# A change to a kernel

A Trainium2 kernel in Tile. Each change is traced through the code before it is run; then its result is given, and at the end why.

## The inputs

From the reference program:

~~~python
D_MODEL = 1024
BATCH = 1
SEQ = 512
DEPTH = 2
DEC_BATCH = 8
DEC_SEQ = 1
PAST_LEN = 4096
PAGE_SIZE = 128
N_AB = (DEPTH + 1) // 2
N_C = DEPTH // 2
D_S5 = D_MODEL // 2
S5_GROUP = 16
S5_GROUPS = D_S5 // S5_GROUP
S5_STATE = 64
D_HG = D_MODEL // 2
HG_DK = 128
HG_HEADS = D_HG // HG_DK
HG_DV = D_HG // HG_HEADS
HG_CHUNK = 16
D_AB_IN = D_S5 + 4 * D_HG
D_CONF = D_MODEL
CONF_W = 31
N_MEM = 256
X_HEADS = 4
X_HEAD_DIM = D_MODEL // X_HEADS
D_FF = ((8 * D_MODEL // 3 + 127) // 128) * 128
FFN_W = 3
EPS = 1e-6
N_NORMS = 7
NG_MIX_PRE, NG_MIX_POST, NG_X_PRE, NG_X_POST, NG_FFN_PRE, NG_FFN_POST, NG_MEM = range(N_NORMS)
kernel_name = 'hybrid_s5_hgrn2_conformer_decoder_step'
~~~

The reference program's inputs, by name, type and shape:

~~~text
x_prompt: float32 [1, 512, 1024]
x_sample: float32 [8, 1, 1024]
cache_mem_k: float32 [2, 8, 256, 4, 256]
cache_mem_v: float32 [2, 8, 256, 4, 256]
state_s5_re: float32 [1, 8, 32, 64]
state_s5_im: float32 [1, 8, 32, 64]
state_hgrn: float32 [1, 8, 4, 128, 128]
state_conf: float32 [1, 8, 30, 1024]
state_ffn: float32 [2, 8, 2, 2816]
mem_prompt: float32 [1, 256, 1024]
norm_gains: float32 [2, 7, 1024]
w_ab_in: float32 [1, 1024, 2560]
w_ab_out: float32 [1, 1024, 1024]
s5_lambda_re: float32 [1, 32, 64]
s5_lambda_im: float32 [1, 32, 64]
s5_b_re: float32 [1, 32, 64, 16]
s5_b_im: float32 [1, 32, 64, 16]
s5_c_re: float32 [1, 32, 16, 64]
s5_c_im: float32 [1, 32, 16, 64]
s5_d: float32 [1, 512]
s5_log_dt: float32 [1, 32]
s5_w_glu: float32 [1, 512, 512]
s5_b_glu: float32 [1, 512]
hg_lb_logits: float32 [1, 512]
hg_gnorm: float32 [1, 512]
w_conf_in: float32 [1, 1024, 2048]
conf_dw: float32 [1, 31, 1024]
conf_dw_b: float32 [1, 1024]
conf_ln_g: float32 [1, 1024]
conf_ln_b: float32 [1, 1024]
w_conf_out: float32 [1, 1024, 1024]
w_xq: float32 [2, 1024, 1024]
w_xk: float32 [2, 1024, 1024]
w_xv: float32 [2, 1024, 1024]
w_xo: float32 [2, 1024, 1024]
w_ffn_in: float32 [2, 1024, 5632]
ffn_dw: float32 [2, 3, 2816]
ffn_dw_b: float32 [2, 2816]
w_ffn_out: float32 [2, 2816, 1024]
~~~

## The kernel

This version passes the check below. Parts that the changes do not touch are left out, as marked.

~~~python
import math
from contextlib import ExitStack
import numpy as np
import concourse.bass as bass
import concourse.tile as tile
from concourse import mybir
F32 = mybir.dt.float32
F32R = mybir.dt.float32r
I32 = mybir.dt.int32
AF = mybir.ActivationFunctionType
ALU = mybir.AluOpType
AX = mybir.AxisListType
PSUM = bass.MemoryType.PSUM
DRAM = bass.MemoryType.DRAM
P = 128
D = 1024
KC = D // P
LP = 512
NB = 8
NT = LP + NB
# ... lines 21 to 26 left out
RF = ()
RC = ()
CUT0 = (2, 1)
CUTC = (2, 1)
CUTQ = (0, 1)
CUTF = (2, 1)
GW = (10, 11, 12, 13, 14)
HGRN = (('t', 0), ('L', (0, 1, 2, 3)), 0, ('L', (0, 1, 2, 3)), ('s', 0), ('t', 1), ('q', 0), 1, ('L', (0, 1, 2, 3)), ('s', 1), 2, ('q', 1), ('L', (0, 1, 2, 3)), ('t', 2), ('s', 2), ('q', 2), ('L', (0, 1, 2, 3)), ('L', (0, 1, 2, 3)), ('M',), ('o', 0), ('t', 3), ('L', (0, 1, 2, 3)), ('s', 3), ('q', 3), ('K', 0), 3, ('V', 0), ('K', 1), ('K', 2), ('V', 1), ('o', 2), ('N', 0), ('N', 1), 4, ('K', 3), ('V', 2), 5, ('V', 3), ('N', 2), ('N', 3), ('R',))
MEMN = (-1, -1, -1, -1)
MEMG = ((0, 1, 2, 3), ())
CPAIR = (1, 3)
NE = "VG"
# ... lines 39 to 46 stand in the diff
ATT = 'p0 p1 s7 t0 m0 p2 t1 b0 b1 v0 b2 b3 p3 t2 b4 b5 t3 b6 b7 f0 v1'
DIRECT1 = 4
POOL_X = (3, 6, 7)
NPART = 6
DEPTH = 2
NM = 256
XH = 4
NFF = 22
QUARTERS = ((0, 6), (6, 12), (12, 17), (17, 22))
CW = 31
EPS = 1e-6
NG = 32
TS5 = 8
NK5 = LP // TS5
U5 = NK5 + 2 * NB
H5 = NK5 + NB
# ... lines 63 to 65 left out
def _cols(n):
    a = _col[0]
    _col[0] += n
    return a
PC_G = _cols(DEPTH * 7 * KC)
PC_D = _cols(4)
PC_BG = _cols(4)
PC_LB = _cols(4)
PC_GN = _cols(4)
PC_CW = _cols(CW * KC)
PC_CB = _cols(KC)
PC_LG = _cols(KC)
PC_LNB = _cols(KC)
PC_FW = _cols(DEPTH * 3 * NFF)
PC_FB = _cols(DEPTH * NFF)
# ... lines 81 to 87 stand in the diff
NSLAB = 21
def trunk(ctx, tc, I, O, dbg=None):
    nc = tc.nc
    V, A, G, T = nc.vector, nc.scalar, nc.gpsimd, nc.tensor
    const = ctx.enter_context(tc.tile_pool(name="const", bufs=1))
    xres = ctx.enter_context(tc.tile_pool(name="xres", bufs=1))
    slabs = ctx.enter_context(tc.tile_pool(name="slabs", bufs=NSLAB))
    wpool = ctx.enter_context(tc.tile_pool(name="wpool", bufs=3))
    small = ctx.enter_context(tc.tile_pool(name="small", bufs=4))
    psA = ctx.enter_context(tc.tile_pool(name="psA", bufs=3, space=PSUM))
    psB = ctx.enter_context(tc.tile_pool(name="psB", bufs=2, space=PSUM))
    def slab(name, dt=F32, n=NT):
        return slabs.tile([P, n], dt, tag="slab", name=name)
# ... lines 101 to 104 left out
    def pa(name):
        return psA.tile([P, 1024], F32, tag="pa", name=name)
    def pb(name):
        return psB.tile([P, 512], F32, tag="pb", name=name)
    def act(out, in_, f, **kw):
        A.activation(out, in_, f, **kw)
    def preload(f, src):
        t = small.tile([P, 1], F32, tag="tab", name="tab", bufs=1)
        act(t, src[:, 0:1], f, scale=0.0, bias=eps)
    def tt(e, out, a, b, op):
        e.tensor_tensor(out, a, b, op=op)
    def stt(out, in0, s, in1, op0, op1):
        V.scalar_tensor_tensor(out, in0, s, in1, op0=op0, op1=op1)
    def ts(e, out, in0, s1, s2, op0, op1=None):
        if op1 is None:
            e.tensor_scalar(out, in0, s1, None, op0=op0)
        else:
            e.tensor_scalar(out, in0, s1, s2, op0=op0, op1=op1)
    MUL, ADD, SUB = ALU.mult, ALU.add, ALU.subtract
# ... lines 124 to 132 left out
    tmask = cst[:, 393:401]
    qmask = cst[:, 401:409]
    sign = cst[:, 409:410]
    xt = xres.tile([P, KC, NT], F32, name="x")
    x = [xt[:, c] for c in range(KC)]
# ... lines 138 to 140 left out
    def pcol(base, c):
        return par[:, base + c:base + c + 1]
    def raw_w(src, nk=KC, n=P):
        raw = wpool.tile([P, nk, n], F32, tag="wraw", name="wraw", bufs=3)
        nc.sync.dma_start(raw, src)
        return raw
    def load_w(src, lo_eng=None, nk=KC, n=P, pool=None):
        raw = wpool.tile([P, nk, n], F32, tag="wraw", name="wraw", bufs=3)
        nc.sync.dma_start(raw, src)
        hi, lo = [], []
        step = nk if pool else (nk + 1) // 2
        for k0 in range(0, nk, step):
            m = min(step, nk - k0)
# ... lines 154 to 158 left out
            act(h, raw[:, k0:k0 + m], AF.Copy)
            tt(lo_eng or V, w, raw[:, k0:k0 + m], f32(h), SUB)
# ... lines 161 to 163 left out
    def mm(ps, w, acts, hvs=(0, 1), last=True, first=True):
        wh, wl = w
        n = len(acts)
        for k, (hi, lo) in enumerate(acts):
            for i, (a, b) in enumerate(((wh, hi), (wh, lo), (wl, hi))):
                for hv in hvs:
                    o, _, m = HALVES[hv]
                    T.matmul(ps[:, o:o + m], a[k], b[hv],
# ... lines 172 to 174 left out
    def project_first(acts, ws, raw=(), nrm=None, cut=0):
        pss = [pa("pf") for _ in ws]
        if nrm is not None:
            nrm.gather()
        for part in (slice(0, 2), slice(2, None)):
# ... lines 180 to 187 left out
        for i in raw:
            t = slab("raw")
# ... lines 190 to 192 left out
    def column_sums(accs, hv, issued=None):
        m = HALVES[hv][2]
        b = pb("pcs")
# ... lines 196 to 200 left out
    def rstd(accs, n, hv, y, s_, issued=None):
        y, s_ = halves(y)[hv], halves(s_)[hv]
        rstd_of(column_sums(accs, hv, issued), n, y, s_)
    def rstd_of(ps, n, y, s_):
        act(y, ps, AF.Abs_reciprocal_sqrt, scale=1.0 / n, bias=eps)
        act(s_, y, AF.Square, scale=math.sqrt(0.5 / n))
        stt(s_, ps, n * EPS, s_, ADD, MUL)
        V.scalar_tensor_tensor(y, s_, 1.5, y, op0=SUB, op1=MUL, reverse0=True)
# ... lines 209 to 229 left out
    def half_split(src, g, name, hv, lo_eng=None):
# ... lines 231 to 238 left out
    def split(src, g, name, lo_eng=None):
# ... lines 240 to 263 left out
    def out_proj(w_of, acts, l, kind, nxt, first=(), part=None, also={}):
        s = Sum(KC)
        part = part or {}
        ys = [part[n] if n in part else slab("y") for n in range(KC)]
# ... lines 268 to 280 left out
        for n in range(KC - TAIL):
            ps = first[n] if n < len(first) else mm(pa("po"), load(n), inputs(n))
            sq = slab("sqy")
            evac(n, ps, sq, ys[n], slice(0, NT))
# ... lines 285 to 288 left out
    def tail(ns, ys, s, load, inputs, evac, nxt):
        ws = [load(n) for n in ns]
        sqs = [slab("sqy") for _ in ns]
        for hv in range(2):
            _, c0, m = HALVES[hv]
            for i, n in enumerate(ns):
                ps = mm(pa("pt"), ws[i], inputs(n), (hv,))
                evac(n, ps, sqs[i], ys[n], slice(c0, c0 + m))
# ... lines 297 to 302 left out
    class Boundary:
# ... lines 304 to 307 left out
        def half(self, hv, ys, s):
            if hv == 0:
                self.rp, self.rs = slab("rstd"), slab("rs")
            _, c0, m = HALVES[hv]
            cs = slice(c0, c0 + m)
            for c in POOL_X:
                act(ys[c][:, cs], ys[c][:, cs], AF.Copy, scale=self.gains[c])
# ... lines 315 to 347 left out
    def mixer0(nxt):
        nc.sync.dma_start(par[:, :PC_D], I["par"][:, :PC_D])
        wu = []
        def load_x(c, n, hv):
            _, c0, m = HALVES[hv]
            nc.sync.dma_start(xt[:, c:c + n, c0:c0 + m], I["xT"][:, c:c + n, c0:c0 + m])
        for step in START:
            if isinstance(step, int):
                wu.append(load_w(I["w_ab_in"][step]))
            else:
                load_x(*step)
        nc.sync.dma_start(cst, I["cst"])
        nc.sync.dma_start(par[:, PC_D:], I["par"][:, PC_D:])
        nrm = Norm(0, G_MIX_PRE)
        xs = nrm.xs
        for hv in range(2):
            for c in range(KC):
                nrm.piece(c, hv)
        def perm(ap):
            return ap.rearrange("p (s k) -> p k s", s=TS5)
        def nat(ap):
            return ap.rearrange("p (k s) -> p k s", s=TS5)
        ya = [None] * 4
        yb = [None] * 4
        with ExitStack() as es:
# ... lines 373 to 383 stand in the diff
            PW = s5.tile([P, 2, 9, 16], F32, name="PW")
# ... lines 385 to 391 stand in the diff
            cm2 = s5.tile([P, 4, 16], F32, name="cm2")
            def cmul(e, o_r, o_i, a_r, a_i, b_r, b_i, t1, t2):
                tt(e, t1, a_r, b_r, MUL)
                tt(e, t2, a_i, b_i, MUL)
                tt(e, o_r, t1, t2, SUB)
                tt(e, t1, a_r, b_i, MUL)
                tt(e, t2, a_i, b_r, MUL)
                tt(e, o_i, t1, t2, ADD)
            def powers(W):
                for n in (1, 2, 4):
                    bc = [W[:, i, n, :][:, None, :].to_broadcast([P, n, 16]) for i in range(2)]
# ... lines 403 to 405 left out
            ei_ = s5.tile([P, 16], I32, name="expi")
            def exp_vec(out, a, n, r_, y):
                ts(V, r_, a, -87.0, 88.0, ALU.max, ALU.min)
                ts(V, n, r_, 1.0 / math.log(2.0), 12582912.0, MUL, ADD)
                ts(V, n, n, -12582912.0, None, ADD)
                stt(r_, n, -0.693359375, r_, MUL, ADD)
                stt(r_, n, 2.12194440e-4, r_, MUL, ADD)
                ts(V, y, r_, 1.0 / math.factorial(8), 1.0 / math.factorial(7), MUL, ADD)
                tt(V, y, y, r_, MUL)
                for k in range(6, 0, -1):
                    stt(y, y, 1.0 / math.factorial(k), r_, ADD, MUL)
                ts(V, n, n, 127.0, 8388608.0, ADD, MUL)
                V.tensor_copy(ei_, n)
                stt(out, y, 1.0, ei_.bitcast(F32), ADD, MUL)
            def s5_powers():
                lr, li, ldt = sp[:, S_LR:S_LR + 16], sp[:, S_LI:S_LI + 16], sp[:, S_DT:S_DT + 16]
                dt, mag, th, n, q, z, den, w = pt_
                exp_vec(dt, ldt, n, q, z)
                tt(V, w, lr, dt, MUL)
                exp_vec(mag, w, n, q, z)
                tt(V, th, li, dt, MUL)
                big = 12582912.0
                ts(V, n, th, 1.0 / (2 * math.pi), big, MUL, ADD)
                ts(V, n, n, -big, None, ADD)
                c1 = float(np.float32(6.28125))
                c2 = float(np.float32(2 * math.pi - c1))
                c3 = float(np.float32(2 * math.pi - c1 - c2))
                stt(th, n, -c1, th, MUL, ADD)
                stt(th, n, -c2, th, MUL, ADD)
                stt(th, n, -c3, th, MUL, ADD)
                pi_f = float(np.nextafter(np.float32(math.pi), np.float32(0)))
                ts(V, th, th, pi_f, -pi_f, ALU.min, ALU.max)
                ts(V, n, th, -1.0, None, MUL)
                tt(V, n, n, th, ALU.max)
                ts(V, n, n, -1.0, math.pi / 2, MUL, ADD)
                act(q, th, AF.Sin)
                act(z, n, AF.Sin)
                G.memset(PW[:, 0, 0, :], 1.0)
                G.memset(PW[:, 1, 0, :], 0.0)
                G.memset(PA[:, 0, 0, :], 1.0)
                G.memset(PA[:, 1, 0, :], 0.0)
                ar, ai = PW[:, 0, 1, :], PW[:, 1, 1, :]
                tt(V, ar, mag, z, MUL)
                tt(V, ai, mag, q, MUL)
                tt(V, den, lr, lr, MUL)
                tt(V, w, li, li, MUL)
                tt(V, den, den, w, ADD)
                V.reciprocal(den, den)
                ts(V, w, ar, -1.0, None, ADD)
                tt(V, q, w, lr, MUL)
                tt(V, z, ai, li, MUL)
                tt(V, q, q, z, ADD)
                tt(V, q, q, den, MUL)
                tt(V, z, ai, lr, MUL)
                tt(V, w, w, li, MUL)
                tt(V, z, z, w, SUB)
                tt(V, z, z, den, MUL)
                er = q[:, :, None].to_broadcast([P, 16, 16])
                ei = z[:, :, None].to_broadcast([P, 16, 16])
                def v(o):
                    return sp[:, o:o + 256].rearrange("p (j c) -> p j c", c=16)
                b1 = s5.tile([P, 16, 16], F32, tag="sop", name="b1", bufs=NSOP)
                b2 = s5.tile([P, 16, 16], F32, tag="sop", name="b2", bufs=NSOP)
                cmul(V, BB[:, 0], BB[:, 1], er, ei, v(S_BR), v(S_BI), b1, b2)
                powers(PW)
                for i in range(2):
# ... lines 472 to 488 stand in the diff
                full = [P, 8, 16, 8]
                pr = [PR[:, i, js, :][:, :, None, :].to_broadcast(full) for i in range(2)]
                bb = [BB[:, i, js, :][:, :, :, None].to_broadcast(full) for i in range(2)]
                t = sop([P, 8, 16, 8], "tX")
                tt(V, X[0], pr[0], bb[0], MUL)
                tt(V, t, pr[1], bb[1], MUL)
                tt(V, X[0], X[0], t, SUB)
                tt(V, X[1], pr[0], bb[1], MUL)
                tt(V, t, pr[1], bb[0], MUL)
                tt(V, X[1], X[1], t, ADD)
                M = [sop([P, 8, P], f"M{i}") for i in range(2)]
                for i in range(2):
                    ps = pa("pM")
# ... lines 502 to 568 stand in the diff
                for i in range(2):
                    ps = pa("pS")
                    pv = ps.rearrange("p (b n) -> p b n", b=2)[:, :, :4 * H5].rearrange(
                        "p b (j n) -> p b j n", n=H5)
                    for j in range(8):
                        for g2 in range(2):
                            T.matmul(pv[g2 * 64:g2 * 64 + 64, j // 4, j % 4, :],
                                     M[i][:, j, g2 * 64:g2 * 64 + 64], Us[hf, 2 * j + g2][:, 0:H5],
                                     start=True, stop=True)
                    for b in range(2):
                        j0 = hf * 8 + b * 4
                        dst = W[:, i].rearrange("p q (j b) -> p j b q", b=8)[:, j0:j0 + 4]
                        src = pv[:, b, :, NB:].rearrange("p j (b q) -> p j b q", q=8)
                        if i:
                            V.tensor_copy(dst, src)
                        else:
                            act(dst, src, AF.Copy)
                        act(Ws[:, i, j0:j0 + 4, :], pv[:, b, :, 0:NB], AF.Copy)
            def s5_scan():
                Wv = W.rearrange("p i q (j b) -> p i q j b", b=8)
# ... lines 589 to 592 left out
                nai = s5.tile([P, 16], F32, name="nai")
                ts(V, nai, a8i, -1.0, None, MUL)
                t1 = s5.tile([P, 2, 16, 8], F32, name="t1")
                t2 = s5.tile([P, 2, 16, 8], F32, name="t2")
                for q in range(1, 8):
                    hp = Wv[:, :, q - 1]
                    tt(V, t1, hp, a8r[:, None, :, None].to_broadcast(f4), MUL)
                    tt(V, t2[:, 0], hp[:, 1], nai[:, :, None].to_broadcast(f3), MUL)
                    tt(V, t2[:, 1], hp[:, 0], a8i[:, :, None].to_broadcast(f3), MUL)
                    tt(V, t1, t1, Wv[:, :, q], ADD)
                    tt(V, Wv[:, :, q], t1, t2, ADD)
                B = s5.tile([P, 2, 9, 16], F32, name="Bs")
                G.memset(B[:, :, 0, :], 0.0)
                V.tensor_copy(B[:, :, 1, :], Wv[:, :, 7, :, 0])
                b8r, b8i = PA[:, 0, 8, :], PA[:, 1, 8, :]
                nbi = s5.tile([P, 16], F32, name="nbi")
                ts(V, nbi, b8i, -1.0, None, MUL)
                for b in range(1, 8):
                    hp = B[:, :, b, :]
                    tt(V, t1[:, :, :, 0], hp, b8r[:, None, :].to_broadcast([P, 2, 16]), MUL)
                    tt(V, t2[:, 0, :, 0], hp[:, 1], nbi, MUL)
                    tt(V, t2[:, 1, :, 0], hp[:, 0], b8i, MUL)
                    tt(V, t1[:, :, :, 0], t1[:, :, :, 0], Wv[:, :, 7, :, b], ADD)
                    tt(V, B[:, :, b + 1, :], t1[:, :, :, 0], t2[:, :, :, 0], ADD)
                nc.sync.dma_start(O["p_s5"], B[:, :, 8, :])
                f7 = [P, 7, 8, 8]
                Hsts = []
                for hf in range(2):
                    js = slice(hf * 8, hf * 8 + 8)
                    Hs = sop([P, 2, 8, H5], "Hs")
# ... lines 623 to 643 stand in the diff
                a1 = [PW[:, i, 1, :][:, :, None].to_broadcast([P, 16, 8]) for i in range(2)]
                sh = s5.tile([P, 2, 16, NB], F32, name="shs")
# ... lines 646 to 675 stand in the diff
            def s5_split(z):
                t = s5.tile([P, 2, NT], F32R, tag="sop", name="zsp", bufs=NSOP)
                act(t[:, 0], z, AF.Copy)
                tt(V, t[:, 1], z, f32(t[:, 0]), SUB)
                zsp.append((halves(t[:, 0]), halves(t[:, 1])))
            def s5_glu(n):
                ps = mm(pa("pg"), load_w(I["w_glu"][n], nk=4), zsp)
                g = zs[n]
                act(ps, ps, AF.Sigmoid, bias=pcol(PC_BG, n))
                tt(V, g, g, ps, MUL)
                ya[n] = [], []
                for hv in range(2):
                    hi, lo = xslab("yah", hv), xslab("yal", hv)
                    gp = perm(g[:, :LP])[:, hv * 32:hv * 32 + 32]
                    act(nat(hi[:, :256]), gp, AF.Copy)
                    if hv:
                        act(hi[:, 256:], g[:, LP:], AF.Copy)
                    tt(V, nat(lo[:, :256]), gp, nat(f32(hi[:, :256])), SUB)
                    if hv:
                        tt(V, lo[:, 256:], g[:, LP:], f32(hi[:, 256:]), SUB)
                    ya[n][0].append(hi)
                    ya[n][1].append(lo)
            lbt = const.tile([P, 4, 4], F32, name="lbt")
            def lower_bound():
                lg = par[:, PC_LB:PC_LB + 4]
                m_, e_, lb, om = (lbt[:, i] for i in range(4))
                ts(V, m_, lg, 1.0, None, MUL)
                tt(V, e_, lg, m_, SUB)
# ... lines 704 to 706 left out
                tt(V, lb, e_, e_, SUB)
                ts(V, om, lb, -1.0, 1.0, MUL, ADD)
            hz = {}
            def block(h, i):
                ps = mm(pa("ph"), load_w(I["w_ab_in"][4 + 4 * i + h], G if 4 * h + i in GW else V), xs)
                z = slab(("hq", "hf", "hv", "hg")[i])
                tt(V, z, ps, r, MUL)
                if i == 0:
                    act(z, z, AF.Silu)
                elif i != 2:
                    act(z, z, AF.Sigmoid)
                if i == 1:
                    ts(G, z, z, lbt[:, 3, h:h + 1], lbt[:, 2, h:h + 1], MUL, ADD)
                hz.setdefault(h, {})[i] = z
            todo = [(h, i) for h in range(HH) for i in range(4)]
# ... lines 722 to 727 stand in the diff
                in_u(pu[n])
            s5_powers()
            lower_bound()
            in_u(mm(pa("pu"), load_w(I["w_ab_in"][3]), xs))
# ... lines 732 to 745 stand in the diff
                s5_out(c)
            for z in zs:
                s5_split(z)
            for n in range(4):
                s5_glu(n)
        with ExitStack() as es:
            hg = es.enter_context(tc.tile_pool(name="hg", bufs=1))
            mk = hg.tile([P, 4, P], I32, name="mk")
            nc.sync.dma_start(mk, I["hmask"])
            def hslab(name):
                return hg.tile([P, LP], F32, tag="hsl", name=name, bufs=14)
            def ch(c):
                return slice(c * P, (c + 1) * P)
# ... lines 759 to 761 left out
            def prepare(h):
                q, f, v, og = (hz[h][i] for i in range(4))
                S0[h] = hg.tile([P, NB, P], F32, tag="S0", name="S0", bufs=2)
                nc.sync.dma_start(S0[h], I["hgS"][:, h])
                k[h] = hg.tile([P, NT], F32, tag="hk", name="hk", bufs=4)
                ts(G, k[h], f, -1.0, 1.0, MUL, ADD)
                pt = pb("pvt")
                for c in range(4):
                    T.transpose(pt[:, ch(c)], v[:, ch(c)], ident)
# ... lines 771 to 777 left out
                ps = pb("pat")
                scores(h, ps, q)
                tt(V, v4(att[h]), v4(ps), ident[:, None, :].to_broadcast([P, 4, P]), MUL)
            def scores(h, ps, qq):
                for c in range(4):
                    T.matmul(ps[:, ch(c)], k[h][:, ch(c)], qq[:, ch(c)], start=True, stop=True)
            sv = {}
            def s_turn(h):
                q, f, v, og = (hz[h][i] for i in range(4))
                pst = pb("pst")
                T.transpose(pst[0:NB, 0:P], v[:, LP:NT], ident)
                T.transpose(pst[0:NB, P:2 * P], k[h][:, LP:NT], ident)
# ... lines 790 to 792 left out
                for b in range(NB):
                    act(vd[:, b], vs[:, 0], AF.Copy, scale=bmask[0:NB, b:b + 1])
                sv[h] = vs, vd
            def s_state(h):
                f, (vs, vd) = hz[h][1], sv[h]
                pv = pa("pvs")
                for j in range(2):
                    T.matmul(pv[:, j * 512:j * 512 + 512], vs[:, 1], vd[:, 4 * j:4 * j + 4, :],
                             start=True, stop=True)
                for b in range(NB):
                    stt(S0[h][:, b, :], S0[h][:, b, :], f[:, LP + b:LP + b + 1], pv[:, b * P:(b + 1) * P],
                        MUL, ADD)
                nc.sync.dma_start(O["s_hgrn"][:, h], S0[h])
            def s_query(h):
                if h % 2 == 0:
                    sv["pq"] = pa("phs")
                o = 32 * (h % 2)
                for j in range(2):
                    T.matmul(sv["pq"][o:o + 32, j * 512:j * 512 + 512], hz[h][0][:, NT - 32:NT],
# ... lines 812 to 815 left out
                tt(V, m, sv["pq"][0:64].rearrange("p (b n) -> p b n", b=NB),
                   qmask[0:64, :, None].to_broadcast([64, NB, P]), MUL)
                os_ = hg.tile([64, P], F32, tag="vs", name="os", bufs=2)
                V.tensor_reduce(os_, m.rearrange("p b n -> p n b"), axis=AX.X, op=ADD)
                sv["os"] = os_
            def s_out(h):
                pst = pb("pst")
                T.transpose(pst[:, 0:64], sv["os"], ident[0:64, 0:64])
                for i in range(2):
                    act(hz[h + i][0][:, LP:], pst[:, 32 * i + 24:32 * i + 32], AF.Copy)
            def levels(hs):
                fo = 0
                far = {}
                for lev in range(7):
                    hh = 1 << lev
                    nb = LP // (2 * hh)
                    for i, h in enumerate(hs):
                        if lev < 3:
                            ps = pb("pat")
                            scores(h, ps, Q[h])
                        elif lev == 3:
                            if i % 2 == 0:
                                pfar = pa("pfar")
                            far[h] = ps = pfar[:, i % 2 * 512:i % 2 * 512 + 512]
                            scores(h, ps, Q[h])
                        else:
                            ps = far[h]
                            for c in range(4):
                                for s0 in range(0, P, 2 * hh):
                                    a = c * P + s0
                                    T.matmul(ps[s0:s0 + hh, a + hh:a + 2 * hh], k[h][:, a:a + hh],
                                             Q[h][:, a + hh:a + 2 * hh], start=True, stop=True, tile_position=(0, s0))
                        if lev < 3:
                            V.copy_predicated(v4(att[h]), mk[:, lev][:, None, :].to_broadcast([P, 4, P]), v4(ps))
                        elif lev == 6:
                            V.copy_predicated(v4(att[h]), mk[:, 3][:, None, :].to_broadcast([P, 4, P]), v4(ps))
# ... lines 852 to 877 left out
            def values(h):
                S = St[h]
                po = pb("pho")
# ... lines 881 to 932 left out
    def mixer1(bd, nxt, kvp, hs, mem):
        nrm, xs = bd.nrm, bd.nrm.xs
        l = 1
        with ExitStack() as es:
            cf = es.enter_context(tc.tile_pool(name="cf", bufs=1))
            cw = par[:, PC_CW:PC_CW + CW * KC].rearrange("p (c j) -> p c j", j=CW)
            us, cs = [], [None] * KC
# ... lines 940 to 952 left out
                c = cs[n] = cf.tile([P, NT], F32, tag="cc", name="cc", bufs=KC)
# ... lines 954 to 1053 left out
    def mem_rstd(acc):
        pm = pb("pms")
        T.matmul(pm[:, :NM], ones, acc[:, :NM], start=True, stop=True)
        y, s_ = slab("mr", n=NM), slab("ms", n=NM)
        act(y, pm[:, :NM], AF.Abs_reciprocal_sqrt, scale=1.0 / D, bias=eps)
        act(s_, y, AF.Square, scale=math.sqrt(0.5 / D))
        stt(s_, pm[:, :NM], D * EPS, s_, ADD, MUL)
        ms = const.tile([P, NM], F32, name="mrs")
        V.scalar_tensor_tensor(ms, s_, 1.5, y, op0=SUB, op1=MUL, reverse0=True)
        mrs.append(ms)
    def mem_piece(l, i, mt, out, pool=None):
        c = 2 * i
        m2 = mt.rearrange("p (c n) -> p c n", c=2)
        tt(G if i in MEMG[l] else V, m2, m2, mrs[0][:, None, :].to_broadcast([P, 2, NM]), MUL)
# ... lines 1068 to 1074 left out
        for j in range(2):
            ci = slice(j * NM, (j + 1) * NM)
# ... lines 1077 to 1110 left out
    def memory_v(l, m, kvp, out):
        out += [kvp.tile([P, 2, D], F32R, tag=t, name=t) for t in ("Vh", "Vl")]
        Vh, Vl = out
        for nh in range(2):
            ps = pa("pvv")
            for kp in range(4):
                src = I["w_xv"][l, nh, kp]
# ... lines 1118 to 1139 left out
    def attention(bd, l, kv, ap, nxt, spare=None):
# ... lines 1141 to 1174 left out
        def s_softmax():
# ... lines 1176 to 1179 left out
            p = ap.tile([P, NM], F32, tag="sp", name="sp")
# ... lines 1181 to 1187 left out
            for bq in range(2):
                pms.append([])
                for mt_ in range(2):
# ... lines 1191 to 1196 left out
                    src = pt[:, mt_ * P:mt_ * P + P].rearrange("p (i n) -> p n i", n=32)
# ... lines 1198 to 1211 left out
        def s_finish(pso):
            o = ap.tile([P, NM], F32, tag="sp", name="so")
# ... lines 1214 to 1217 left out
            for h in range(XH):
                for dc in range(2):
                    src = pt[:, dc * P + 32 * h:dc * P + 32 * h + NB]
# ... lines 1221 to 1242 left out
        def p_turn(p, PTh, PTl, half):
# ... lines 1244 to 1249 left out
            pv = pt.rearrange("p (a n) -> p a n", n=P)
# ... lines 1251 to 1306 left out
    def ffn(bd, l, groups, extra, nxt, also=None):
        nrm, xs = bd.nrm, bd.nrm.xs
        with ExitStack() as es:
# ... lines 1310 to 1316 left out
            def hist_ops():
                tt(G, hist, st[:, 0], fw[:, 0, :, None].to_broadcast([P, NFF, NB]), MUL)
                tt(G, h2, st[:, 1], fw[:, 1, :, None].to_broadcast([P, NFF, NB]), MUL)
# ... lines 1320 to 1323 left out
            wi = lambda f: load_w(I["w_ffn_in"][l, f], G)
            def branch(f, pa_, pb_):
                a = slab("fa")
                tt(V, a, pa_, r, MUL)
                G.tensor_copy(ftail[:, f, :], a[:, LP - 2:])
                c = slab("fc")
                act(c, a, AF.Identity, scale=fw[:, 2, f:f + 1], bias=pcol(PC_FB + l * NFF, f))
                stt(c[:, 1:LP], a[:, 0:LP - 1], fw[:, 1, f:f + 1], c[:, 1:LP], MUL, ADD)
                stt(c[:, 2:LP], a[:, 0:LP - 2], fw[:, 0, f:f + 1], c[:, 2:LP], MUL, ADD)
# ... lines 1333 to 1339 left out
                tt(V, lo, c, f32(hi), SUB)
                return halves(hi), halves(lo)
            for ti, (f0, f1) in enumerate(groups):
                hs = []
                for f in range(f0, f1):
                    if f == 0:
# ... lines 1346 to 1348 left out
                        hs.append(branch(0, *p0[:2]))
                    else:
                        pa_ = p0[2] if f == 1 else mm(pa("pfa"), wi(f), xs)
                        pb_ = mm(pa("pfb"), wi(NFF + f), xs)
                        hs.append(branch(f, pa_, pb_))
                load = lambda n, p=None: load_w(I["w_ffn_out"][l, n, :, f0:f1, :], nk=f1 - f0, pool=p)
                if ti < len(groups) - 1:
                    for n in range(KC):
                        ps = mm(pa("pfo"), load(n), hs)
                        if ti == 0:
                            ys[n] = slab("fy")
# ... lines 1360 to 1368 left out
                for n in range(KC - FTAIL):
                    sq = slab("sqy")
                    evac(n, mm(pa("pfo"), load(n), hs), sq, ys[n], slice(0, NT))
# ... lines 1372 to 1375 left out
    def q_loads(l):
        return [lambda n=n: load_w(I["w_xq"][l, n], G if LG[1][n] else V) for n in range(3)]
    def ffn_loads(l):
        return [lambda n=n, e=e: load_w(I["w_ffn_in"][l, n], G if e else V) for n, e in zip((0, NFF, 1), LG[2])]
# ... lines 1380 to 1389 left out
    b3 = Boundary(gains(0, G_FFN_POST), 1, G_MIX_PRE, [lambda n=n, e=e: load_w(I["w_conf_in"][n], G if e else V) for n, e in zip((KC, 0, KC + 1), LG[0])])
# ... lines 1391 to 1404 left out
def _blocks(w):
    k, n = w.shape
    return np.ascontiguousarray(w.reshape(k // P, P, n // P, P).transpose(2, 1, 0, 3))
def _pack(a):
    return a.reshape(-1, P).T
def _inputs(inp):
    f = {k: np.asarray(v) for k, v in inp.items()}
    r = {}
    x = np.concatenate([f["x_prompt"].reshape(LP, D), f["x_sample"].reshape(NB, D)], 0)
    r["xT"] = np.ascontiguousarray(x.T.reshape(KC, P, NT).transpose(1, 0, 2))
    r["memT"] = np.ascontiguousarray(f["mem_prompt"][0].T.reshape(KC, P, NM).transpose(1, 0, 2))
    r["par"] = np.ascontiguousarray(np.concatenate([
        _pack(f["norm_gains"]), _pack(f["s5_d"]), _pack(f["s5_b_glu"]), _pack(f["hg_lb_logits"]),
        _pack(f["hg_gnorm"]),
        f["conf_dw"][0].T.reshape(KC, P, CW).transpose(1, 0, 2).reshape(P, KC * CW),
        _pack(f["conf_dw_b"]), _pack(f["conf_ln_g"]), _pack(f["conf_ln_b"]), _pack(f["ffn_dw"]),
        _pack(f["ffn_dw_b"])], axis=1))
    def gp(a):
        return a.reshape((16, P) + a.shape[2:])
    lr, li = gp(f["s5_lambda_re"][0]).T, gp(f["s5_lambda_im"][0]).T
    ldt = gp(np.broadcast_to(f["s5_log_dt"][0][:, None], (NG, 64))).T
# ... lines 1426 to 1444 stand in the diff
    c[:, 256:384] = 1.0
    c[:NB, 384:392] = np.eye(NB, dtype=np.float32)
    c[:, 392] = EPS
    c[:, 393:401] = np.arange(P)[:, None] % 8 <= np.arange(8)[None, :]
    c[:, 409] = np.where(np.arange(P) < 64, 1.0, -1.0)
    c[:, 401:409] = np.arange(P)[:, None] % 32 == 24 + np.arange(8)[None, :]
    r["cst"] = c
    s, t = np.arange(P)[:, None], np.arange(P)[None, :]
    m = np.zeros((P, 4, P), np.int32)
    for i in range(3):
        h = 1 << i
# ... lines 1456 to 1458 left out
    r["hgS"] = np.ascontiguousarray(f["state_hgrn"][0].transpose(2, 1, 0, 3))
    r["stc"] = np.ascontiguousarray(f["state_conf"][0].reshape(NB, CW - 1, KC, P).transpose(3, 2, 1, 0))
    r["stf"] = np.ascontiguousarray(f["state_ffn"].reshape(DEPTH, NB, 2, NFF, P).transpose(4, 0, 2, 3, 1))
    r["cK"] = np.ascontiguousarray(
        f["cache_mem_k"].reshape(DEPTH, 2, 4, NM, KC, P).transpose(0, 4, 1, 5, 2, 3))
    r["cV"] = np.ascontiguousarray(f["cache_mem_v"].reshape(DEPTH, NB, NM, D))
# ... lines 1465 to 1467 left out
    for n in ("w_xq", "w_xk", "w_xo", "w_ffn_in", "w_ffn_out"):
        r[n] = np.stack([_blocks(f[n][l]) for l in range(DEPTH)])
    r["w_xv"] = np.ascontiguousarray(
        f["w_xv"].reshape(DEPTH, 4, 2, P, 2, 512).transpose(0, 4, 1, 3, 2, 5))
# ... lines 1472 to 1478 left out
def _build(nc, arrays, dbg=None):
    I = {k: nc.dram_tensor(k, v.shape, mybir.dt.from_np(v.dtype), kind="ExternalInput").ap()
         for k, v in arrays.items()}
    O = {k: nc.dram_tensor("o_" + k, s, F32, kind="ExternalOutput").ap() for k, s in _OUTS.items()}
    with tile.TileContext(nc, schedule_with_timeline_sim=True) as tc, ExitStack() as ctx:
        trunk(ctx, tc, I, O, dbg)
def _results(g):
    y = g["yT"].transpose(1, 0, 2).reshape(D, NT).T
    p5 = g["p_s5"].transpose(1, 2, 0).reshape(2, 1, 1, NG, 64)
    s5 = g["s_s5"].transpose(1, 3, 2, 0).reshape(2, 1, NB, NG, 64)
    pf = g["ffn_t"][:, :, :, 0:2].transpose(1, 3, 2, 0).reshape(DEPTH, 1, 2, NFF * P)
    sf = np.concatenate([
        g["s_ffn0"].transpose(1, 3, 2, 0).reshape(DEPTH, NB, 1, NFF * P),
        g["ffn_t"][:, :, :, 2:].transpose(1, 3, 2, 0).reshape(DEPTH, NB, 1, NFF * P)], axis=2)
    out = (
        y[:LP].reshape(1, LP, D), y[LP:].reshape(NB, 1, D), p5[0], p5[1],
        g["p_hgrn"].transpose(1, 0, 2).reshape(1, 1, HH, P, P),
        g["p_conf"].transpose(2, 1, 0).reshape(1, 1, CW - 1, D), pf,
        g["mem_k"].transpose(0, 3, 2, 1).reshape(DEPTH, 1, NM, XH, 256),
        g["mem_v"].reshape(DEPTH, 1, NM, XH, 256), s5[0], s5[1],
        g["s_hgrn"].transpose(2, 1, 0, 3).reshape(1, NB, HH, P, P),
        g["s_conf"].transpose(3, 2, 1, 0).reshape(1, NB, CW - 1, D), sf)
    return tuple(np.ascontiguousarray(a) for a in out)
# ... lines 1502 to 1509 left out
~~~

## The check

Each version is built for the chip and then run in the instruction-level simulator with its race detector on. The run must end, and the outputs must be finite and agree with the reference within bounds. A version can fail by a data race, a semaphore race, a deadlock, NaN or inf, wrong values, a read of memory that it has not written, or a refusal by the build. The simulator fills memory that was never written with NaN and refuses most reads of bytes that still belong to an earlier tile. Tile gives a tile its slot at its first write; tiles of one tag take their slots in the order in which the code first writes them, while other ready work may be reordered; a deadlock over slots is found when the kernel is built.

## Change 1, to the kernel above

~~~diff
--- before.py
+++ after.py
@@ -39,8 +39,8 @@
 LG = ((0, 0, 0), (0, 0, 0), (0, 1, 1))
 POOL_TAPS = {1: 31, 4: 31, 6: 15}
 CSTEP = 13
-FILL = (4, 6)
-NSOP = 9
+FILL = (4, 9)
+NSOP = 7
 START = (0, (0, 2, 0), 1, (2, 2, 0), (4, 4, 0), 2, (0, 4, 1), (4, 4, 1))
 CVP = (0, 1, 0, 1, 0, 1, 0, 1, 0, 1, 0, 1, 0, 0, 0, 1)
 SAFTER = ((), (), (), (0, 1), (2, 3), (4,), (5,), (6,))
@@ -81,7 +81,7 @@
 NPAR = _col[0]
 _col[0] = 0
 S_LR, S_LI, S_DT = _cols(16), _cols(16), _cols(16)
-S_BR, S_BI, S_CA, S_CB = _cols(256), _cols(256), _cols(512), _cols(512)
+S_BR, S_BI, S_CR, S_CI = _cols(256), _cols(256), _cols(256), _cols(256)
 S_H0 = _cols(256)
 NS5P = _col[0]
 NCONST = 256 + 128 + 8 + 1 + 8 + 8 + 1
@@ -373,11 +373,19 @@
             s5 = es.enter_context(tc.tile_pool(name="s5", bufs=1))
             dram = es.enter_context(tc.tile_pool(name="s5d", bufs=1, space=DRAM))
             us = []
+            ud = dram.tile([512, LP], F32, name="ud")
+            uds = dram.tile([512, NB], F32, name="uds")
+            yd = dram.tile([512, LP], F32, name="yd")
+            yds = dram.tile([512, NB], F32, name="yds")
+            kd = dram.tile([2, 16, 16, 256], F32, name="kd")
             def in_u(ps):
                 u = slab("u")
                 tt(V, perm(u[:, :LP])[:, 0:32, :], nat(ps[:, 0:256]), nat(r[:, 0:256]), MUL)
                 tt(V, perm(u[:, :LP])[:, 32:64, :], nat(ps[:, 256:512]), nat(r[:, 256:512]), MUL)
                 tt(V, u[:, LP:], ps[:, 512:520], r[:, LP:], MUL)
+                f0 = len(us) * P
+                nc.sync.dma_start(ud[f0:f0 + P, :], u[:, :LP])
+                nc.sync.dma_start(uds[f0:f0 + P, :], u[:, LP:])
                 us.append(u)
             sp = s5.tile([P, NS5P], F32, name="sp")
             nc.sync.dma_start(sp, I["s5p"])
@@ -385,7 +393,7 @@
             PA = s5.tile([P, 2, 9, 16], F32, name="PA")
             PR = s5.tile([P, 2, 16, 8], F32, name="PR")
             PO = s5.tile([P, 2, 16, 8], F32, name="PO")
-            POs = s5.tile([P, 2, 2, 16, 8], F32, name="POs")
+            Ut = s5.tile([P, NG, U5], F32, name="U")
             BB = s5.tile([P, 2, 16, 16], F32, name="BB")
             pt_ = [s5.tile([P, 16], F32, name=f"pt{i}") for i in range(8)]
             cm1 = s5.tile([P, 4, 16], F32, name="cm1")
@@ -472,17 +480,15 @@
                     V.tensor_copy(PA[:, i, 1, :], PW[:, i, 8, :])
                     for s_ in range(TS5):
                         G.tensor_copy(PR[:, i, :, s_], PW[:, i, 7 - s_, :])
-                        G.tensor_copy(PO[:, i, :, s_], PW[:, i, s_ + 1, :])
+                        G.tensor_copy(PO[:, i, :, s_], PW[:, i, TS5 - s_, :])
                 powers(PA)
-                for d in range(2):
-                    for g2 in range(2):
-                        nc.sync.dma_start(POs[d * 64:d * 64 + 64, :, g2], PO[g2 * 64:g2 * 64 + 64])
-                ts(G, sp[:, S_CA:S_CA + 512], sp[:, S_CA:S_CA + 512], sign, None, MUL)
             ops = {}
             def sop(shape, name):
                 return s5.tile(shape, F32, tag="sop", name=name, bufs=NSOP)
-            TPt = [xt.rearrange("p c n -> p (c n)")[:, h * 2048:(h + 1) * 2048].rearrange(
-                "p (g c t) -> p g c t", g=16, c=16) for h in range(2)]
+            xf = xt.rearrange("p c n -> p (c n)")
+            TPt = [xf[:, h * 2048:(h + 1) * 2048].rearrange("p (g c t) -> p g c t", g=16, c=16)
+                   for h in range(2)]
+            c_r, c_n = (sp[:, o:o + 256].rearrange("p (j c) -> p j c", c=16) for o in (S_CR, S_CI))
             def s5_ops(hf):
                 js = slice(hf * 8, hf * 8 + 8)
                 X = [sop([P, 8, 16, 8], f"X{i}") for i in range(2)]
@@ -502,67 +508,55 @@
                     for j in range(8):
                         T.transpose(ps[:, j * P:(j + 1) * P], X[i][:, j].rearrange("p c s -> p (c s)"), ident)
                     act(M[i].rearrange("p j n -> p (j n)"), ps, AF.Copy)
-                cbd = sop([P, 2, 8, 32], "cbd")
-                nc.sync.dma_start(cbd, I["s5c"][:, :, js])
-                ts(G, cbd[:, 1], cbd[:, 1], -1.0, 0.0, MUL, ADD)
                 pk = pb("pK")
                 for j in range(8):
-                    for i in range(2):
-                        T.matmul(pk[:, j * 32:j * 32 + 32], X[i][:, j].rearrange("p c s -> p (c s)"), cbd[:, i, j],
-                                 start=i == 0, stop=i == 1)
+                    for g2 in range(2):
+                        gp = slice(g2 * 64, g2 * 64 + 64)
+                        o = j * 32 + g2 * 16
+                        for i in range(2):
+                            T.matmul(pk[:, o:o + 16], X[i][gp, j].rearrange("p c s -> p (c s)"),
+                                     (c_r, c_n)[i][gp, hf * 8 + j], start=i == 0, stop=i == 1)
                 KT = s5.tile([P, 256], F32, tag="KT", name="KT", bufs=1)
                 act(KT, pk[:, :256], AF.Copy)
-                return M, KT
-            def s5_toeplitz(hf, KT):
-                for tq in range(2):
+                nc.scalar.dma_start(kd[hf, :, 0:8, :], KT)
+                return M
+            def s5_zero():
+                z = slab("kz")
+                G.memset(z[:112, :256], 0.0)
+                for hf in range(2):
+                    nc.sync.dma_start(kd[hf, :, 8:15, :], z[:112, :256])
+            def s5_toeplitz(hf):
+                for q in range(2):
                     raw = sop([P, 4, 256], "kts")
-                    G.memset(raw[96:P], 0.0)
-                    for t4 in range(4):
-                        sh = 7 - (tq * 4 + t4)
-                        nc.sync.dma_start(raw[0:P - sh, t4], KT[sh:P])
-                    for t4 in range(4):
-                        t8 = tq * 4 + t4
-                        act(TPt[hf][:, :, :, t8], raw[:, t4].rearrange("p (g c) -> p g c", c=16), AF.Copy,
-                            scale=tmask[:, t8:t8 + 1])
+                    k0 = kd[hf]
+                    src = bass.AP(k0.tensor, k0.offset + q * 1024, [[4096, 16], [256, 8], [1, 1024]])
+                    nc.sync.dma_start(raw.rearrange("p t n -> p (t n)"), src)
+                    act(TPt[hf][:, :, :, q * 4:q * 4 + 4], raw.rearrange("p t (g c) -> p g c t", c=16), AF.Copy)
             def s5_E(hf):
                 js = slice(hf * 8, hf * 8 + 8)
                 full = [P, 8, 16, 8]
-                E = []
-                for g2 in range(2):
-                    po = [POs[:, i, g2, js, :][:, :, None, :].to_broadcast(full) for i in range(2)]
-                    cc = [sp[:, o:o + 512].rearrange("p (g j c) -> p g j c", g=2, c=16)[:, g2, js, :, None]
-                          .to_broadcast(full) for o in (S_CA, S_CB)]
-                    e, t = sop([P, 8, 16, 8], f"E{g2}"), sop([P, 8, 16, 8], "tE")
-                    tt(G, e, po[0], cc[0], MUL)
-                    tt(G, t, po[1], cc[1], MUL)
-                    tt(G, e, e, t, SUB)
-                    E.append(e)
+                po = [PO[:, i, js, :][:, :, None, :].to_broadcast(full) for i in range(2)]
+                cr, cn = (c[:, js][:, :, :, None].to_broadcast(full) for c in (c_r, c_n))
+                E = [sop(full, f"E{i}") for i in range(2)]
+                t = sop(full, "tE")
+                tt(V, E[0], cr, po[0], MUL)
+                tt(V, t, cn, po[1], MUL)
+                tt(V, E[0], E[0], t, ADD)
+                tt(V, E[1], cn, po[0], MUL)
+                tt(V, t, cr, po[1], MUL)
+                tt(V, E[1], E[1], t, SUB)
                 return E
-            ud = dram.tile([512, LP], F32, name="ud")
-            uds = dram.tile([512, NB], F32, name="uds")
-            yd = dram.tile([512, LP], F32, name="yd")
-            yds = dram.tile([512, NB], F32, name="yds")
             Us = {}
-            def by_pos(t, hf):
-                return t[hf * 256:hf * 256 + 256, :].rearrange("(g c) (s k) -> (c s) g k", c=16, s=TS5)
-            def by_chan(t, hf):
-                return t[hf * 256:hf * 256 + 256, :].rearrange("(g c) b -> c g b", c=16)
             def s5_u(hf):
-                for q in range(2):
-                    f0 = (hf * 2 + q) * P
-                    nc.sync.dma_start(ud[f0:f0 + P, :], us[hf * 2 + q][:, :LP])
-                    nc.sync.dma_start(uds[f0:f0 + P, :], us[hf * 2 + q][:, LP:])
-                for g0 in range(0, 16, 6):
-                    n = min(6, 16 - g0)
-                    gs = slice(g0, g0 + n)
-                    U = slab("U", n=6 * U5).rearrange("p (g n) -> p g n", g=6)[:, :n]
-                    G.memset(U[:, :, 0:NB], 0.0)
-                    G.memset(U[:, :, NB + NK5:U5], 0.0)
-                    nc.sync.dma_start(U[:, :, NB:NB + NK5], by_pos(ud, hf)[:, gs])
-                    nc.sync.dma_start(U[7:P:8, :, 0:NB], by_chan(uds, hf)[:, gs])
-                    nc.sync.dma_start(U[0:P:8, :, NB + NK5:U5], by_chan(uds, hf)[:, gs])
-                    for g in range(n):
-                        Us[hf, g0 + g] = U[:, g]
+                gs = slice(hf * 16, hf * 16 + 16)
+                rows = slice(hf * 256, hf * 256 + 256)
+                nc.sync.dma_start(Ut[:, gs, NB:NB + NK5],
+                                  ud[rows].rearrange("(g c) (s k) -> (c s) g k", c=16, s=TS5))
+                samp = uds[rows].rearrange("(g c) b -> c g b", c=16)
+                nc.sync.dma_start(Ut[7:P:8, gs, 0:NB], samp)
+                nc.sync.dma_start(Ut[0:P:8, gs, NB + NK5:U5], samp)
+                for g in range(16):
+                    Us[hf, g] = Ut[:, hf * 16 + g]
             W = s5.tile([P, 2, 8, 128], F32, name="W")
             Ws = s5.tile([P, 2, 16, NB], F32, name="Ws")
             def s5_inputs(hf, M):
@@ -623,21 +617,16 @@
                     Hv = Hs[:, :, :, :NK5].rearrange("p i j (b q) -> p i q j b", q=8)
                     Bv = [B[:, i, 0:8, js].rearrange("p b j -> p j b")[:, None].to_broadcast(f7) for i in range(2)]
                     Pv = [PA[:, i, 1:8, js][:, :, :, None].to_broadcast(f7) for i in range(2)]
-                    m = [sop([P, 2, 7, 8, 8], f"m{i}") for i in range(2)]
-                    for k in range(2):
-                        tt(V, m[0][:, k], Pv[k], Bv[k], MUL)
-                        tt(V, m[1][:, k], Pv[k], Bv[1 - k], MUL)
                     h0 = sp[:, S_H0:S_H0 + 256].rearrange("p (i j b) -> p i j b", i=2, b=NB)[:, :, js, :]
                     act(Hs[:, :, :, NK5:], h0, AF.Copy)
                     for i in range(2):
                         act(Hv[:, i, 0], B[:, i, 0:8, js].rearrange("p b j -> p j b"), AF.Copy)
-                        tt(V, m[i][:, 0], m[i][:, 0], m[i][:, 1], ADD if i else SUB)
-                        tt(V, Hv[:, i, 1:8], m[i][:, 0], Wv[:, i, 0:7, js], ADD)
-                    Hst = sop([P, 2, 8, H5], "Hst")
-                    for i in range(2):
-                        for g2 in range(2):
-                            nc.sync.dma_start(Hst[i * 64:i * 64 + 64, g2], Hs[g2 * 64:g2 * 64 + 64, i])
-                    Hsts.append(Hst)
+                        m = sop([P, 2, 7, 8, 8], f"m{i}")
+                        tt(V, m[:, 0], Pv[0], Bv[i], MUL)
+                        tt(V, m[:, 1], Pv[1], Bv[1 - i], MUL)
+                        tt(V, m[:, 0], m[:, 0], m[:, 1], ADD if i else SUB)
+                        tt(V, Hv[:, i, 1:8], m[:, 0], Wv[:, i, 0:7, js], ADD)
+                    Hsts.append(Hs)
                 return Hsts, t1, t2
             def s5_state(t1, t2):
                 h0 = sp[:, S_H0:S_H0 + 256].rearrange("p (i j b) -> p i j b", i=2, b=NB)
@@ -646,30 +635,37 @@
                 cmul(V, sh[:, 0], sh[:, 1], h0[:, 0], h0[:, 1], a1[0], a1[1], t1[:, 0], t1[:, 1])
                 tt(V, sh, sh, Ws, ADD)
                 nc.sync.dma_start(O["s_s5"], sh)
-            def s5_emit(hf, Hst, E):
+            def s5_emit(hf, Hs, E):
                 Y = sop([P, 16, H5], "Y")
                 for gq in range(2):
                     ps = pa("pY")
                     pv = ps.rearrange("p (b n) -> p b n", b=2)[:, :, :4 * H5].rearrange(
                         "p b (g n) -> p b g n", n=H5)
-                    for g8 in range(8):
-                        g = gq * 8 + g8
-                        j, g2 = divmod(g, 2)
-                        o = pv[:, g2, g8 // 2, :]
-                        T.matmul(o, E[g2][:, j].rearrange("p c t -> p (c t)"), Hst[:, g2, j, :], start=True, stop=False)
-                        T.matmul(o, TPt[hf][:, g].rearrange("p c t -> p (c t)"), Us[hf, g][:, NB:U5],
-                                 start=False, stop=True)
+                    for g4 in range(4):
+                        j = gq * 4 + g4
+                        for i in range(2):
+                            for g2 in range(2):
+                                gp = slice(g2 * 64, g2 * 64 + 64)
+                                T.matmul(pv[:, g2, g4, :], E[i][gp, j].rearrange("p c t -> p (c t)"),
+                                         Hs[gp, i, j, :], start=i == 0, stop=False)
+                        for g2 in range(2):
+                            g = 2 * j + g2
+                            T.matmul(pv[:, g2, g4, :], TPt[hf][:, g].rearrange("p c t -> p (c t)"), Us[hf, g][:, NB:U5],
+                                     start=False, stop=True)
                     for b in range(2):
                         act(Y[:, gq * 8 + b:gq * 8 + 8:2, :], pv[:, b], AF.Copy)
-                nc.sync.dma_start(by_pos(yd, hf), Y[:, :, 0:NK5])
-                nc.sync.dma_start(by_chan(yds, hf), Y[0:P:8, :, NK5:H5])
+                rows = slice(hf * 256, hf * 256 + 256)
+                nc.sync.dma_start(yd[rows].rearrange("(g c) (t k) -> (c t) g k", c=16, t=TS5), Y[:, :, 0:NK5])
+                nc.sync.dma_start(yds[rows].rearrange("(g c) b -> c g b", c=16), Y[7:P:8, :, NK5:H5])
             zs = []
             def s5_out(c):
                 y = sop([P, NT], "y5")
                 u = us[c]
                 nc.sync.dma_start(y[:, :LP], yd[c * P:(c + 1) * P, :])
                 nc.sync.dma_start(y[:, LP:], yds[c * P:(c + 1) * P, :])
-                stt(u, u, pcol(PC_D, c), y, MUL, ADD)
+                us_, ys_ = (v[:, :LP].rearrange("p (s k) -> p s k", s=TS5) for v in (u, y))
+                stt(us_, us_, pcol(PC_D, c), ys_[:, ::-1, :], MUL, ADD)
+                stt(u[:, LP:], u[:, LP:], pcol(PC_D, c), y[:, LP:], MUL, ADD)
                 act(u, u, AF.Gelu_apprx_tanh)
                 zs.append(u)
             zsp = []
@@ -722,6 +718,10 @@
             def fill(n):
                 for _ in range(n):
                     block(*todo.pop(0))
+            s5_zero()
+            G.memset(Ut[:, :, 0:NB], 0.0)
+            G.memset(Ut[:, :, NB + NK5:U5], 0.0)
+            ts(G, sp[:, S_CI:S_CI + 256], sp[:, S_CI:S_CI + 256], -1.0, None, MUL)
             pu = project_first(xs, wu, (), nrm, CUT0)
             r = nrm.r
             for n in range(3):
@@ -732,14 +732,15 @@
             fill(FILL[0])
             s5_u(0)
             s5_u(1)
+            M = [s5_ops(hf) for hf in range(2)]
             for hf in range(2):
-                M, KT = s5_ops(hf)
-                s5_inputs(hf, M)
-                s5_toeplitz(hf, KT)
+                s5_inputs(hf, M[hf])
+                s5_toeplitz(hf)
+            E = [s5_E(hf) for hf in range(2)]
             fill(FILL[1])
             Hsts, t1, t2 = s5_scan()
             for hf in range(2):
-                s5_emit(hf, Hsts[hf], s5_E(hf))
+                s5_emit(hf, Hsts[hf], E[hf])
             s5_state(t1, t2)
             fill(len(todo))
             for c in range(4):
@@ -1426,19 +1427,10 @@
     def bp(a):
         return gp(a).transpose(1, 0, 2).reshape(P, 256)
     cr, ci = f["s5_c_re"][0].transpose(0, 2, 1), f["s5_c_im"][0].transpose(0, 2, 1)
-    def stacked(a, b):
-        return np.concatenate([a, b], 1).reshape(16, 2, P, 16).transpose(2, 1, 0, 3).reshape(P, 512)
     def hp(a):
         return gp(a.transpose(1, 2, 0)).transpose(1, 0, 2).reshape(P, P)
-    def blockdiag(c):
-        o = np.zeros((2, 64, 16, 2, 16), np.float32)
-        v = c.reshape(16, 2, 64, 16)
-        for g in range(2):
-            o[g, :, :, g, :] = v[:, g].transpose(1, 0, 2)
-        return o.reshape(P, 16, 32)
-    r["s5c"] = np.ascontiguousarray(np.stack([blockdiag(cr), blockdiag(ci)], 1))
     r["s5p"] = np.ascontiguousarray(np.concatenate([
-        lr, li, ldt, bp(f["s5_b_re"][0]), bp(f["s5_b_im"][0]), stacked(cr, ci), stacked(ci, cr),
+        lr, li, ldt, bp(f["s5_b_re"][0]), bp(f["s5_b_im"][0]), bp(cr), bp(ci),
         hp(f["state_s5_re"][0]), hp(f["state_s5_im"][0])], axis=1))
     c = np.zeros((P, NCONST), np.float32)
     c[:, 0:P] = np.eye(P, dtype=np.float32)
~~~

### Trace

1. Hunks in order.
- `FILL` (4,6)→(4,9); `NSOP` 9→7 slots of tag "sop".
- `S_CA,S_CB` (512 each) become `S_CR,S_CI` (256 each); `sp` shrinks.
- DRAM tiles move up, `kd` [2,16,16,256] is new; `in_u` stores `u` to `ud`/`uds`.
- `POs` removed; `Ut` [P,32,80] added.
- `PO` order reversed; `TPt` still aliases `xt`; views `c_r`, `c_n`.
- `pk` matmuls now use partition halves `gp`; `KT` goes to `kd`; new `s5_zero`, `s5_toeplitz`, `s5_E`, `s5_u`.
- `s5_scan`: `m` allocated per `i`, `Hst` removed.
- `s5_emit`: matmuls by halves into `pY`; reversed `t` in `yd`, undone in `s5_out`.
- Call order: both `M`, then both `E` before `fill(FILL[1])` and `s5_scan`.
- Host: `s5c` removed, `bp(cr), bp(ci)` packed.

2. Slots of "sop", 7 available, in code order. Can a first write wait on a release that depends on itself?
- `b1`, `b2` die after `cmul`.
- `s5_ops(0)`: X0, t, X1, M0, M1 = 5. X and t are released after the transposes and `pk` matmuls, leaving M0, M1.
- `s5_ops(1)`: 2 + 5 = 7, and t is already dead when M is written. Fits; 4 remain.
- `s5_inputs(0)` frees two; `kts` ×2 are short-lived; `s5_inputs(1)` frees the rest.
- `s5_E(0)`: E0, t, E1; `s5_E(1)`: the same, peak 5, leaving 4 live until `s5_emit`.
- `s5_scan` hf=0: Hs (5), m0 (6), m1 (7 at most). hf=1: Hs (6), m0 (7), m1 waits for m0. m0's last reader is `tt(V, Hv[:, i, 1:8], m[:, 0], ...)`, which precedes m1's write and needs nothing from it.
- `s5_emit(0)`: 4 E + 2 Hs + Y = 7. Y is written after its matmuls, and the second `gq` needs no new "sop" tile.
- `s5_out`/`s5_split`: y5 dies at once, four `zsp` stay. Within 7.
No cycle on this tag.

3. Tag "slab", 21 slots. Before the change, during the scan: `us` 4, `U` 6, `hz` 4+6=10, total 20 plus `r`. After: `us` 4, `hz` 4+9=13, no `U`, total 17 plus `r`; `kz` dies after two DMAs. `fill(len(todo))` pops the last 3, ending at 4+16 as before. Pressure does not rise.

4. SBUF per partition. `Ut` adds 32·80·4 = 10240 B. Removed: `POs` 2048 B, `sp` 512 columns = 2048 B, two "sop" slots. The largest "sop" tile is [P,16,72] or [P,2,8,72] fp32 = 4608 B, so 9216 B. Net −3072 B.

5. `kd`: who writes before the read? Per hf, strides are 4096 (c), 256 (row), 1.
- `KT` (128 partitions, c·8+s) writes rows 0..7; `z[:112, :256]` (16·7 partitions) writes rows 8..14 with zeros. Row 15 is never written.
- The read `[[4096,16],[256,8],[1,1024]]` at offset `q*1024`: partition (c,s), element (t4,n) sits at row q·4+s+t4. q=0 covers rows 0..10; q=1, s=7, t4=3 gives row 4+7+3 = 14. Row 15 is not reached.
- The AP is built on `k0.tensor`, the same tile. Whether Tile tracks a hand-built AP is not in the printed lines, and the Trainium skill does not say; no finding rests on it.

6. Toeplitz values. `TPt[.., t']` at partition (c,s) is KT[s+t'], and KT row s carries A^(7−s) from `PR`. So the power is 7−t'−s. With true t = 7−t' that is A^(t−s), and zero rows apply for s+t' > 7, meaning s > t. `PO[..., s_] = PW[TS5 - s_]` gives A^(8−t') = A^(t+1), indices 8..1 inside the 9 powers. `ys_[:, ::-1, :]` restores the order. The sample output needs t=0, t'=7: `Y[7:P:8]`. Consistent.

7. Signs. `c_n` = −ci is written by the `ts(G, ...)` after the `sp` DMA and before any reader. E0 = cr·pr − ci·pi = Re(CP). E1 = −ci·pr − cr·pi = −Im(CP). E0·Hr + E1·Hi = Re(CP·H). For `pk`, Xr·cr − Xi·ci is the real part. `Ut` memsets precede the row-7 and row-0 sample DMAs, and columns 8..71 are filled on all partitions for both halves.

8. PSUM in `s5_emit`. `pv[:, g2, g4, :]` is bank g2 of the `pa` tile, columns g4·72.
- j=0: (i0,g2=0) start in bank 0; (i0,g2=1) start in bank 1; (i1) adds in each bank; the Toeplitz matmul adds and stops.
- g4=1..3: `start` clears the bank's bits after the earlier group has finished; data stays.
- Partitions 0..63 write only bank 0 and 64..127 only bank 1. The author separated the two halves by bank here. The following Toeplitz matmul uses all 128 rows, which is a full-array instruction.

9. PSUM in `s5_ops`. `pk = pb("pK")` is [P,512] fp32, one 2 KiB bank.
- Written-bits: j=0,g2=0 columns 0..15 start, then add; g2=1 columns 16..31 start, then add; last j=7,g2=1 columns 240..255. Groups are sequential, so no start clears an open group.
- Row position: `X[i][gp, j]` and `(c_r, c_n)[i][gp, ...]` have K=64 and start at partition 0 for g2=0, 64 for g2=1. The Trainium skill, "TensorE: Matmul & The Clock Gate", states that the tile's row position comes from the operands' start partition, and that matmuls on distinct row groups run concurrently although they start and end in program order.
- Output is M=128 partitions, so both row tiles write all four quadrants of the same bank.
- Neighbours on TensorE: (j0,g2=0,i=1) is followed directly by (j0,g2=1,i=0), then (j0,g2=1,i=1) by (j1,g2=0,i=0), and so on, 15 switches per half.
- Does anything order them? The columns are disjoint, so there is no data dependency. Tile gives two TensorE instructions queue order only, which does not suffice across row tiles, and no other engine touches `pk` until `act(KT, ...)`.
- The Trainium skill, "PSUM — Partial Sum Buffer", states that different row tiles may not access one bank at the same time, that software must synchronise them, and that it was measured as a collision error at four or more fp32 columns. These matmuls write 16.
- The replaced code used all 128 partitions with block-diagonal `cbd`. The unchanged `pS` matmuls split by output partition, which is column tiling and allowed.
This is an unordered pair of writes to one bank and quadrant from different row tiles.

10. Operand legality elsewhere. `s5_E` reads two SBUF inputs, both from partition 0. Matmul operands start at 0 or 64 with both inputs matching. `nc.scalar.dma_start` moves SBUF to DRAM without a cast. The reversed view steps inside the partition, on a middle dimension.

11. Weighing. Slots, space, coverage of `kd` and the arithmetic close. The row-tile conflict on `pK` is fixed by program structure, present on every schedule, and met in `s5_ops(0)`, ahead of the `kd` read and `s5_emit`. Ranked below it are a build refusal of the same pattern and an untracked read of `kd`. The forecast is a PSUM bank conflict.

Verdict before the run: it fails with a data race (chance of passing: 22 in 100).

### Result

The version failed with a data race.

~~~text
PsumBankConflict: PSUM bank conflict (core 0): PE WRITE(pK_936) and the earlier PE WRITE(pK_936) both use PSUM bank 6, partitions 0-31, and nothing orders them: the earlier instruction is PE instruction #406 and engine PE is only synchronized with PE instructions through #340. PSUM collision: two Tensor Engine matmuls from different row tiles (stationary operands at SBUF partitions 0 and 64, tiling mode 64x128) write the same PSUM bank quadrant (partitions 0-127 and 0-127) without ordering. The PE array runs different row tiles of one tiling mode concurrently; on trn2 this is NRT error 1004 (PSUM_COLLISION) at 4 or more fp32 columns per matmul and silently wrong sums at 1-2 columns.
Prior Instruction I-938 :  PE Matmult out=[dt.float32@pK_936_set:[[512, 128], [1, 16]]] in=[dt.float32@sp_191_set+816:[[1328, 64], [1, 16]], dt.float32@X1_906_set:[[1024, 64], [1, 128]]] start_tensor_calc=False stop_tensor_calc=True tile_size=(64, 128) tile_position=(0, 0) 
Current Instruction I-939 :  PE Matmult out=[dt.float32@pK_936_set+16:[[512, 128], [1, 16]]] in=[dt.float32@sp_191_set+85552:[[1328, 64], [1, 16]], dt.float32@X0_905_set+65536:[[1024, 64], [1, 128]]] start_tensor_calc=True stop_tensor_calc=False tile_size=(64, 128) tile_position=(64, 0) 
~~~

## Trying a fix

Step 9 found this: I-938 (X1, tile_position (0, 0)) and I-939 (X0, tile_position (64, 0)) both write pK_936, bank 6, at columns 0 and 16. Each row tile needs its own bank; a two-bank `pa` tile split by g2, as in `pY`, supplies it.

~~~diff
--- before.py
+++ after.py
@@ -509,14 +509,16 @@
                         T.transpose(ps[:, j * P:(j + 1) * P], X[i][:, j].rearrange("p c s -> p (c s)"), ident)
                     act(M[i].rearrange("p j n -> p (j n)"), ps, AF.Copy)
-                pk = pb("pK")
+                pk = pa("pK")
                 for j in range(8):
                     for g2 in range(2):
                         gp = slice(g2 * 64, g2 * 64 + 64)
-                        o = j * 32 + g2 * 16
+                        o = g2 * 512 + j * 16
                         for i in range(2):
                             T.matmul(pk[:, o:o + 16], X[i][gp, j].rearrange("p c s -> p (c s)"),
                                      (c_r, c_n)[i][gp, hf * 8 + j], start=i == 0, stop=i == 1)
                 KT = s5.tile([P, 256], F32, tag="KT", name="KT", bufs=1)
-                act(KT, pk[:, :256], AF.Copy)
+                kv = KT.rearrange("p (j g c) -> p g j c", g=2, c=16)
+                for g2 in range(2):
+                    act(kv[:, g2], pk[:, g2 * 512:g2 * 512 + 128].rearrange("p (j c) -> p j c", c=16), AF.Copy)
                 nc.scalar.dma_start(kd[hf, :, 0:8, :], KT)
                 return M
~~~

Partitions 0 to 63 now feed only the first bank and 64 to 127 only the second, each with eight sequential groups in columns 0 to 127. The two copies restore the (j, g2, c) order of `KT`. `pK` follows two short-lived `pM` tiles on tag "pa", so its three slots suffice and no PSUM is added. The remaining risk is a fault that the stop hid: the hand-built read of `kd`, or the half-array and full-array mix in `pY`. Chance of passing: 77 in 100.

The patched version passed the check.

The pass confirms that splitting `pK` by bank removes the collision, and no second fault showed in the simulator; the patched version was not run on a chip. The patch cures the fault and adds no ordering between the halves. It gives up one copy for two per `hf`, and `pK` now competes for the three "pa" slots. `s5_emit` needs no such mend, since `pv[:, g2, g4, :]` already keeps the halves in separate banks.

## Why change 1 failed

The rule comes from the message and from the Trainium skill, "PSUM — Partial Sum Buffer": different row tiles may not access one bank at the same time, and software must order them or keep them apart. Queue order does not do that.

Before the change these lines were protected by the block-diagonal `cbd`, which let each matmul contract all 128 partitions as a single row tile.

On a chip. The harm is real: both sources give error 1004 at 4 or more fp32 columns, and these matmuls write 16.

The trace in hindsight. Step 9 decided it and holds, its count of 15 switches per half included. The counts of step 3, 4+6+10 = 20 slabs before and 4+13 = 17 after, follow from the printed lines, but its last count rests on `HH`, and the slab for `r` on lines left out.

Step 11 ranked a build refusal below the conflict; the result removes it, since the program was built and ran. Step 5 left the tracking of the hand-built `kd` read open. The patched version keeps that read and the `s5_emit` halves, and the simulator raised nothing against either.

To carry over. When a change splits a contraction into matmuls on different row tiles, for instance with operands that start at partitions 0 and 64, compute the PSUM bank and the 32-partition quadrants of each output: disjoint columns of one bank and quadrant can still collide, so such row tiles need separate banks or an explicit ordering.
